# A change to a kernel

A Trainium2 kernel in raw Bass. Each change is traced through the code before it is run; then its result is given, and at the end why.

## The inputs

From the reference program:

~~~python
D_MODEL = 2048
BATCH = 1
SEQ = 512
DEPTH = 1
DEC_BATCH = 1
DEC_SEQ = 32
PAST_LEN = 512
CHUNK = 64
Q_BLOCK = 128
SB_HEAD_DIM = 128
SB_WIDTH = D_MODEL // 2
SB_HEADS = SB_WIDTH // SB_HEAD_DIM
RW_HEAD_DIM = 64
RW_WIDTH = D_MODEL // 2
RW_HEADS = RW_WIDTH // RW_HEAD_DIM
RW_DECAY_RANK = 64
RW_A_RANK = 64
RW_GATE_RANK = 128
RW_PROJ = 3 * RW_WIDTH + RW_DECAY_RANK + RW_A_RANK + RW_GATE_RANK
RW_SPLITS = [RW_WIDTH, 2 * RW_WIDTH, 3 * RW_WIDTH, 3 * RW_WIDTH + RW_DECAY_RANK,
             3 * RW_WIDTH + RW_DECAY_RANK + RW_A_RANK]
N_BRANCH = 2
IN_PROJ = 3 * SB_WIDTH + RW_PROJ + N_BRANCH * D_MODEL
IN_SPLITS = [SB_WIDTH, 2 * SB_WIDTH, 3 * SB_WIDTH, 3 * SB_WIDTH + RW_PROJ,
             3 * SB_WIDTH + RW_PROJ + D_MODEL]
PEER_HEADS = 8
PEER_NKEYS = 128
PEER_EXPERTS = PEER_NKEYS * PEER_NKEYS
PEER_QDIM = 256
PEER_HALF = PEER_QDIM // 2
PEER_TOPK = 16
PEER_TOKEN_BLOCK = 128
RMS_EPS = 1e-6
GN_EPS = 64e-5
~~~

The reference program's inputs, by name, type and shape:

~~~text
x_prompt: float32 [1, 512, 2048]
x_sample: float32 [1, 32, 2048]
cache_sb_k: float32 [1, 1, 512, 8, 128]
cache_sb_v: float32 [1, 1, 512, 8, 128]
state_rwkv_wkv: float32 [1, 1, 16, 64, 64]
state_rwkv_shift: float32 [1, 1, 1, 3328]
norm1_g: float32 [1, 2048]
w_in: float32 [1, 2048, 10496]
rw_mu: float32 [1, 3328]
rw_w0: float32 [1, 1024]
rw_w2: float32 [1, 64, 1024]
rw_a0: float32 [1, 1024]
rw_a2: float32 [1, 64, 1024]
rw_g2: float32 [1, 128, 1024]
rw_k_k: float32 [1, 1024]
rw_k_a: float32 [1, 1024]
rw_r_k: float32 [1, 16, 64]
rw_ln_g: float32 [1, 1024]
rw_ln_b: float32 [1, 1024]
w_branch_sb: float32 [1, 1024, 2048]
w_branch_rw: float32 [1, 1024, 2048]
w_out: float32 [1, 2048, 2048]
norm2_g: float32 [1, 2048]
peer_wq: float32 [1, 2048, 2048]
peer_k1: float32 [1, 128, 128]
peer_k2: float32 [1, 128, 128]
peer_u: float32 [1, 16384, 2048]
peer_v: float32 [1, 16384, 2048]
final_norm_g: float32 [2048]
~~~

## The kernel

This version passes the check below. Parts that the changes do not touch are left out, as marked.

~~~python
from contextlib import ExitStack
import numpy as np
import concourse.bass as bass
from concourse import mybir
F32 = mybir.dt.float32
F32R = mybir.dt.float32r
U32 = mybir.dt.uint32
I32 = mybir.dt.int32
ACT = mybir.ActivationFunctionType
ALU = mybir.AluOpType
AX_X = mybir.AxisListType.X
P = 128
D = 2048
KB = D // P
SEQ, DEC, PAST = 512, 32, 512
T = SEQ + DEC
H2 = T // 2
HEADS = 8
RW = 1024
PAIRS = RW // P
CH = 64
CHUNKS = SEQ // CH
# ... lines 23 to 28 left out
PH, NK, TOPK = 8, 128, 16
NEXP = NK * NK
TD = 416
# ... lines 32 to 38 left out
ZCOL = {3: 0, 1: 128, 2: 512, 0: 928}
# ... lines 40 to 43 left out
GBUF = 3
# ... lines 45 to 69 left out
class Sems:
    def __init__(self, nc, ctx):
        self.nc, self.ctx, self.known = nc, ctx, {}
    def __getitem__(self, name):
        if name not in self.known:
            self.known[name] = self.ctx.enter_context(self.nc.semaphore(name))
# ... lines 76 to 80 left out
    def __call__(self, instruction, wait=True):
# ... lines 82 to 88 left out
class Stream:
    def __init__(self, S, raw, hi, lo, base=0):
        self.S, self.raw, self.hi, self.lo, self.base = S, raw, hi, lo, base
        self.loaded = [S["w_loaded0"], S["w_loaded1"]]
        self.hi_done, self.split_done, self.used = S["w_hi"], S["w_split"], S["w_used"]
    def phase(self, base):
        return Stream(self.S, self.raw, self.hi, self.lo, base)
# ... lines 96 to 99 left out
    def load(self, sp, src, c, per=0, i=0):
        sp.wait_ge(self.split_done, 2 * per * i + 2 * (self.base + c) + 2)
# ... lines 102 to 105 left out
    def split_hi(self, act, c, per=0, i=0):
        act.wait_ge(self.loaded[c % 2], per * 8 * i + 16 * ((self.base + c) // 2 + 1))
        act.wait_ge(self.used, 2 * per * i + 2 * (self.base + c) + 2)
        act.activation(self.hi[:, c % 2, :], self.raw[:, c % 2, :], ACT.Copy).then_inc(self.hi_done, 2)
    def split_lo(self, pool, c, per=0, i=0):
        pool.wait_ge(self.hi_done, 2 * per * i + 2 * (self.base + c) + 2)
        pool.tensor_tensor(self.lo[:, c % 2, :], self.raw[:, c % 2, :], self.hi[:, c % 2, :].bitcast(F32),
                           ALU.subtract).then_inc(self.split_done, 2)
    def half(self, t, c, h):
        return t[:, c % 2, :].rearrange("p (k e n) -> p k e n", k=2, e=2)[:, :, h, :]
    def split_hi_half(self, act, c, h):
        if h == 0:
            act.wait_ge(self.loaded[c % 2], 16 * ((self.base + c) // 2 + 1))
        act.wait_ge(self.used, 2 * (self.base + c) + h + 1)
        act.activation(self.half(self.hi, c, h), self.half(self.raw, c, h), ACT.Copy).then_inc(self.hi_done, 1)
    def split_lo_half(self, pool, c, h):
        pool.wait_ge(self.hi_done, 2 * (self.base + c) + h + 1)
        pool.tensor_tensor(self.half(self.lo, c, h), self.half(self.raw, c, h), self.half(self.hi, c, h).bitcast(F32),
                           ALU.subtract).then_inc(self.split_done, 1)
    def ready(self, pe, c, per=0, i=0, half=1):
        pe.wait_ge(self.split_done, 2 * per * i + 2 * (self.base + c) + 5 + half)
    def wait_used(self, eng, c, per=0, i=0, half=1):
        eng.wait_ge(self.used, 2 * per * i + 2 * (self.base + c) + 5 + half)
class Rows:
    def __init__(self, S, A, u_d, ui, uo, before, halves, per, iters, ui_slots, uo_slots):
        self.A, self.u_d, self.ui, self.uo, self.halves, self.per = A, u_d, ui, uo, halves, per
# ... lines 132 to 139 left out
        self.after = (self.first + steps // halves, self.turned0 + self.ni + steps,
                      [self.loaded0[b] + 16 * (steps // self.ni) if b < self.ni else self.loaded0[b] for b in range(4)], self.stored_at)
# ... lines 142 to 145 left out
    def load(self, sp, c, i=0):
# ... lines 147 to 156 left out
    def store(self, sp, c, i=0):
        sp.wait_ge(self.turned, self.per * i + (self.turned0 + c + 1 + self.ni))
        block = row(self.u_d, (self.per // self.halves) * i + (self.first + c // self.halves))
# ... lines 160 to 167 left out
def product(pe, pieces, w_hi, w_lo, x_hi, x_lo, blocks, first=True, last=True):
    blocks = list(range(blocks) if isinstance(blocks, int) else blocks)
    for k in blocks:
        for w, x in ((w_hi, x_hi), (w_hi, x_lo), (w_lo, x_hi)):
            for n, out in enumerate(pieces):
                a = first and k == blocks[0] and w is w_hi and x is x_hi
                z = last and k == blocks[-1] and w is w_lo
                mm = pe.matmul(out, w(k), x(k, n), start=a, stop=z)
        yield mm
def v_rows(A):
    return A["v"].rearrange("(g k p) (h n) -> g h p k n", k=2, p=P, h=2)
def build(nc, A, O):
    ctx = ExitStack()
    with ctx:
        S = Sems(nc, ctx)
        dram = lambda n, s: nc.dram_tensor(n, s, F32, kind="Internal").ap()
        gates_d = dram("gates_d", (2 * KB, P, T))
        o_d = dram("o_d", (KB, P, T))
        h_d = dram("h_d", (KB, P, T))
        g_d = dram("g_d", (GB_N, P, NK, GB_T))
        pre_d = dram("pre_d", (PRE, P, TD))
        u_d = dram("u_d", (NK, P, D))
        accs = ctx.enter_context(nc.psum_tensor("accs", [P, 4, 512], F32))
        acc = [accs[:, 2 * b:2 * b + 2, :] for b in range(2)]
        psS = ctx.enter_context(nc.psum_tensor("psS", [P, 2, 512], F32))
        psR = ctx.enter_context(nc.psum_tensor("psR", [P, 2, 512], F32))
        sball = lambda n, s, d=F32: ctx.enter_context(nc.sbuf_tensor(n, s, d))
# ... lines 195 to 201 stand in the diff
        base["experts"] = at
        with ExitStack() as front:
            sbf = lambda n, s, d=F32: front.enter_context(nc.sbuf_tensor(n, s, d))
            xh = sbf("xh", [P, KB, T], F32R)
            xl = sbf("xl", [P, KB, T], F32R)
            with ExitStack() as ctx1:
                X = ctx1.enter_context(nc.sbuf_tensor("X", [P, KB, T], F32))
                norm(nc, S, "n1", A, par, eps, psS, X, C_N1, src=lambda a, b: A["xT"][:, a:b, :], hi=xh, lo=xl, W=W,
                     ahead=[A["w_in"][0], A["w_in"][8]])
            rows = attention(nc, S, A, O, W.phase(0), [A["w_in"][48], A["w_in"][49]], acc, psS, psR, xh, xl, gates_d, o_d, u_d)
            rows = rwkv(nc, S, A, O, W.phase(base["rwkv"]), [A["w_br"][0], A["w_br"][1]], acc, psS, psR, xh, xl, par, eps, gates_d, o_d, u_d, rows)
        with ExitStack() as back:
            sbk = lambda n, s, d=F32: back.enter_context(nc.sbuf_tensor(n, s, d))
            hh, hl = sbk("hh", [P, KB, T], F32R), sbk("hl", [P, KB, T], F32R)
            load_h = lambda a, b: h_d[a:b].rearrange("k p t -> p k t")
            rows = mix(nc, S, A, W.phase(base["mix"]), [A["w_out"][0], A["w_out"][1]], acc, psS, psR, hh, hl, gates_d, o_d, u_d, rows)
            with ExitStack() as ctx2:
                X = ctx2.enter_context(nc.sbuf_tensor("X2", [P, KB, T], F32))
                out_projection(nc, S, A, W.phase(base["out"]), [A["w_q"][0], A["w_q"][1]], acc, psS, hh, hl, X, u_d, rows)
                norm(nc, S, "n2", A, par, eps, psS, X, C_N2, hi=hh, lo=hl, keep=load_h)
            IDX, GT = sbk("IDX", [P, P], U32), sbk("GT", [P, P])
# ... lines 223 to 229 stand in the diff
def norm(nc, S, tag, A, par, eps, ps, X, gain, src=None, hi=None, lo=None, out=None, W=None, ahead=(), keep=None):
    with ExitStack() as ctx:
        sb = lambda n, s, d=F32: ctx.enter_context(nc.sbuf_tensor(tag + n, s, d))
        SQ, RS, XT, ones = sb("SQ", [P, 2, T]), sb("RS", [P, T]), sb("XT", [P, 4, T]), sb("ones", [P, P])
        sem = lambda n: S[tag + n]
        block = ctx.enter_context(nc.Block())
        @block.sync
        def _(sp):
            if src is not None:
                for q in range(4):
# ... lines 240 to 242 left out
            for c, unit in enumerate(ahead):
                W.load(sp, unit, c)
            if keep is not None:
# ... lines 246 to 248 left out
            if out is not None:
# ... lines 250 to 255 left out
        def _(act):
            for k in range(0 if keep is not None else KB):
                if src is not None and k % 4 == 0:
                    act.wait_ge(sem(f"loaded{k // 4}"), 16)
                if k >= 2:
                    act.wait_ge(sem("summed"), k - 1)
                act.activation(SQ[:, k % 2, :], X[:, k, :], ACT.Square).then_inc(sem("square"), 1)
            if keep is None:
                act.wait_ge(sem("summed"), KB)
            act.wait_ge(sem("set"), 3 if tag == "n1" else 1)
            act.activation(RS[:, :].rearrange("p (h t) -> p h t", h=2), ps[:, :, 0:H2], ACT.Sqrt,
                           bias=eps[:, 0:1], scale=1.0 / D).then_inc(sem("square"), 1)
            for c in range(len(ahead)):
                W.split_hi(act, c)
            if hi is not None:
                for k in range(KB):
                    act.wait_ge(sem("scaled"), k + 2)
                    act.activation(hi[:, k, :], XT[:, k % 4, :], ACT.Copy).then_inc(sem("hi"), 1)
        def split_lo(eng, k):
            eng.wait_ge(sem("hi"), k + 1)
            eng.tensor_tensor(lo[:, k, :], XT[:, k % 4, :], hi[:, k, :].bitcast(F32), ALU.subtract).then_inc(sem(f"lo{k % 2}"), 1)
# ... lines 277 to 287 left out
        def _(pe):
# ... lines 289 to 291 left out
            for k in range(0 if keep is not None else KB):
# ... lines 293 to 296 left out
                mm.then_inc(sem("summed"), 1)
        @block.vector
        def _(dve):
# ... lines 300 to 305 left out
            dve.wait_ge(sem("square"), 1 if keep is not None else KB + 1)
            dve.reciprocal(RS[:, :], RS[:, :]).then_inc(sem("scaled"), 1)
            dve.wait_ge(sem("scaled"), 1)
            for k in range(KB + 2):
                if k < KB:
                    if k >= 4 and hi is not None:
                        dve.wait_ge(sem(f"lo{k % 2}"), (k - 4) // 2 + 1)
# ... lines 313 to 319 left out
def row(t, k):
    return t[k] if isinstance(k, int) else t[bass.ds(k, 1)].rearrange("a p n -> (a p) n")
def unit_product(pe, W, c, acc, xh, xl, per=0, i=0):
# ... lines 323 to 326 left out
def dense_product(pe, W, c, out, xh, xl, per=0, i=0):
# ... lines 328 to 331 left out
def attention(nc, S, A, O, W, ahead, acc, psS, psR, xh, xl, gates_d, o_d, u_d):
    with ExitStack() as ctx:
# ... lines 334 to 340 left out
        UI, UO = sb("at_UI", [P, 2, D]), sb("at_UO", [P, 2, D])
        TURNS = AT_ROWS // HEADS
        R = Rows(S, A, u_d, lambda b: UI[:, b, :], lambda b: UO[:, b, :], None, 1, TURNS, HEADS, 2, 2)
# ... lines 344 to 346 left out
        def z_at(kb, q0=None):
            b = bank_of[kb]
            lo = ZCOL[kb] - zcols[b].start
# ... lines 350 to 389 left out
        def _(pe):
# ... lines 391 to 393 left out
            with pe.Fori(0, HEADS) as i:
# ... lines 395 to 421 left out
                pe.transpose(psR[0:DEC, 1, 0:P], VT[:, SEQ:T], cst["ident"][:, :]).then_inc(S["vt_ready"], 1)
# ... lines 423 to 445 left out
        def _(act):
# ... lines 447 to 451 left out
            with act.Fori(0, HEADS) as i:
                act.wait_ge(S["at_o_read"], i + 1)
                act.wait_ge(S["kv_stored"], 32 * i + 16)
                for u, (dst, scale) in enumerate(((QT, SM_SCALE), (KT, 1.0), (VT, 1.0))):
                    W.wait_used(act, u, UNITS, i)
                    act.activation(dst[:, 0:T].rearrange("p (h t) -> p h t", h=2), acc[u % 2][:, :, 0:H2], ACT.Copy,
                                   scale=scale).then_inc(S["at_acc_free"], 1)
# ... lines 459 to 469 left out
                act.activation(NA[:, :], NA[:, :], ACT.Exp, scale=-1.0).then_inc(S["act_sp"], 1)
# ... lines 471 to 480 left out
                act.activation(VTM[0:DEC, 4, :], psR[0:DEC, 1, 0:P], ACT.Copy).then_inc(S["vtm_evac"], 1)
# ... lines 482 to 490 left out
            act.wait_ge(S["kv_stored"], 32 * HEADS + 16)
            act.wait_ge(S["gate_stored"], 16 * HEADS + 16)
            act.wait_ge(S["o_stored"], 16 * HEADS + 16)
        @block.vector
        def _(dve):
# ... lines 496 to 498 left out
            with dve.Fori(0, HEADS) as i:
# ... lines 500 to 503 left out
                for n, b in enumerate("ABC"):
                    ch(dve.scalar_tensor_tensor(SPL[:, zcols[b]], zbank[b], 0.0, NA[:, zcols[b]], ALU.max, ALU.add), wait=False)
# ... lines 506 to 523 left out
def rwkv(nc, S, A, O, W, ahead, acc, psS, psR, xh, xl, par, eps, gates_d, o_d, u_d, before):
    with ExitStack() as ctx:
# ... lines 526 to 546 left out
        LTR, MTR = sb("LTR", [P, 9, 2, CH]), sb("MTR", [P, 9, 2, CH])
# ... lines 548 to 550 left out
        UO = sb("rw_UO", [P, 2, D // 2])
# ... lines 552 to 555 left out
        TURNS = 2 * RW_ROWS // PAIRS
        R = Rows(S, A, u_d, lambda b: (LTR.rearrange("p a b n -> p (a b n)"), MTR.rearrange("p a b n -> p (a b n)"),
# ... lines 558 to 561 left out
        both = lambda t: t.rearrange("p (h t) -> p h t", h=2)
        rows = lambda hh: slice(CH * hh, CH * hh + CH)
        bank = lambda n: psR[:, n % 2, :]
# ... lines 565 to 619 left out
        def _(pe):
# ... lines 621 to 634 left out
            with pe.Fori(0, PAIRS) as i:
                def gates():
# ... lines 637 to 703 left out
                for n, slots in ((4, range(0, 4)), (5, range(4, 8)), (6, (8,))):
                    slot(n)
                    pass_waits()
                    at = 256 if n == 6 else 0
# ... lines 708 to 801 left out
                last = chain + CHUNKS
# ... lines 803 to 818 left out
        def _(act):
# ... lines 820 to 824 left out
            def evacuate(c, per, i, ready):
# ... lines 826 to 828 left out
                act.activation(EX[:, S0 + 1:S0 + 1 + DEC], acc[c % 2][:, 1, SEQ - H2:H2], ACT.Copy).then_inc(S["rw_acc_free"], 1)
# ... lines 830 to 839 left out
            def gate(i, u):
# ... lines 841 to 843 left out
                act.activation(both(GB[:, :]), acc[c % 2][:, :, 0:H2], ACT.Sigmoid).then_inc(S["rw_acc_free"], 1)
                act.wait_ge(S["rw_acc_free"], UNITS * i + c + 3)
                act.dma_start(gates_d[bass.ds(3 * i + GATE0 + u, 1)].rearrange("a p n -> (a p) n"), GB[:, :]).then_inc(S["rw_gate_stored"], 16)
            with act.Fori(0, PAIRS) as i:
# ... lines 848 to 859 left out
                act.activation(PP[:, :], CC[:, :], ACT.Exp, scale=-KAPPA).then_inc(S["rw_decay"], 1)
                act.activation(SG[:, :], SG[:, :], ACT.Exp, scale=-KAPPA).then_inc(S["rw_decay"], 1)
                act.wait_ge(S["rw_decay"], 4 * i + 1)
                act.activation(CC[:, :], CC[:, :], ACT.Exp, scale=KAPPA).then_inc(S["rw_decay"], 1)
# ... lines 864 to 866 left out
                act.activation(T1[:, :], KM[:, 0:E], ACT.Square, scale=col("k_k")).then_inc(S["rw_square"], 1)
# ... lines 868 to 871 left out
                for t in range(5):
                    act.wait_ge(S["rw_tm"], 5 * i + t + 1)
                    if t == 0:
                        for b in (2, 3):
                            act.wait_ge(R.stored[b], 64 * (TURNS // 4) * i + (R.stored0[b] + 64 * (TURNS // 4) + 64))
# ... lines 877 to 887 left out
                act.activation(both(SG[:, :]), psS[:, :, 0:EH], ACT.Sqrt, bias=eps[:, 1:2],
                               scale=1.0 / CH).then_inc(S["rw_s_free"], 1)
# ... lines 890 to 892 left out
                act.dma_start(o_d[bass.ds(HEADS + i, 1), :, 0:SEQ].rearrange("a p n -> (a p) n"), RM[:, 0:SEQ]).then_inc(S["rw_stored"], 16)
                act.dma_start(o_d[bass.ds(HEADS + i, 1), :, SEQ:T].rearrange("a p n -> (a p) n"), RM[:, S0:S0 + DEC]).then_inc(S["rw_stored"], 16)
# ... lines 895 to 898 left out
            act.wait_ge(S["rw_gate_stored"], 48 * PAIRS + 16)
            act.wait_ge(S["rw_stored"], 64 * PAIRS + 32)
        @block.vector
        def _(dve):
# ... lines 903 to 913 left out
            def mix(ch, dst, mu, at, ready):
# ... lines 915 to 922 left out
            with dve.Fori(0, PAIRS) as i:
# ... lines 924 to 990 left out
                rs(dve.tensor_tensor(tt18, tt18, over(eye, 18), ALU.add), wait=False)
# ... lines 992 to 1016 left out
                for q in range(2):
                    ps = ready(p + 5 + q)
                    o = chunks(AR[:, 1, 0:SEQ], q)
                    rs(dve.tensor_tensor(o, o, slots(ps[:, 0:256], 4), ALU.add), wait=False)
                    read(dve.tensor_copy(chunks(AR[:, 0, 0:SEQ], q), slots(ps[:, 256:512], 4)))
                for q in range(2):
                    ps = ready(p + 7 + q)
                    rs(dve.tensor_tensor(DI[:, q:8:2, :], slots(ps[:, 0:256], 4), over(eye, 4), ALU.add), wait=False)
# ... lines 1025 to 1030 left out
                rs(dve.tensor_tensor(AR[:, 1, smp], AR[:, 1, smp], ps[:, 0:DEC], ALU.add), wait=False)
                rs(dve.tensor_copy(AR[:, 0, smp], ps[:, 64:64 + DEC]), wait=False)
                rs(dve.tensor_tensor(DI[:, 8, :], ps[:, 128:192], eye, ALU.add), wait=False)
# ... lines 1034 to 1036 left out
                for c in range(CHUNKS):
                    ps = ready(chain + c)
                    if c == 0:
                        rs(dve.scalar_tensor_tensor(SF[:, :], ps[:, CH:2 * CH], send, K0[:, 8, :], ALU.mult, ALU.add), wait=False)
                        rs(dve.tensor_tensor(YY[:, S0:S0 + DEC], ps[:, 2 * CH:2 * CH + DEC], AR[:, 0, S0:S0 + DEC], ALU.add), wait=False)
# ... lines 1042 to 1050 left out
                dve.scalar_tensor_tensor(both(T1[:, :]), psS[:, :, 0:EH], -1.0 / CH, both(YY[:, :]), ALU.mult,
                                         ALU.add).then_inc(S["rw_s_free"], 1)
# ... lines 1053 to 1060 left out
def mix(nc, S, A, W, ahead, acc, psS, psR, mh, ml, gates_d, o_d, u_d, before):
    with ExitStack() as ctx:
# ... lines 1063 to 1065 left out
        N = 2
        flat_of = OF.rearrange("p a t -> p (a t)")
        part = lambda n: lambda b: flat_of[:, n * (D // 2):(n + 1) * (D // 2)]
        R = Rows(S, A, u_d, part(0), part(1), before, 2, N, KB // N, 1, 1)
# ... lines 1070 to 1073 left out
        def _(sp):
# ... lines 1075 to 1078 left out
            def block_pair(i, last):
                for u in range(N):
                    sp.wait_ge(S["mx_sum"], N * i + u + 1)
                    for g in range(2):
                        sp.dma_start(G[:, u, g, :], row(gates_d, N * i + u + KB * g)).then_inc(S[f"mx_gates{u}"], 16)
# ... lines 1084 to 1124 left out
        def _(dve):
# ... lines 1126 to 1131 left out
            with dve.Fori(0, KB // N) as i:
                for u in range(N):
# ... lines 1134 to 1140 left out
                    dve.tensor_tensor(MX[:, u, :], g[:, 0, :], g[:, 1, :], ALU.add).then_inc(S["mx_sum"], 1)
# ... lines 1142 to 1147 left out
def out_projection(nc, S, A, W, ahead, acc, psS, mh, ml, X, u_d, before):
    with ExitStack() as ctx:
        sb = lambda n, s, d=F32: ctx.enter_context(nc.sbuf_tensor(n, s, d))
        SQ, ones = sb("wo_SQ", [P, 2, T]), sb("wo_ones", [P, P])
        UI, UO = sb("wo_UI", [P, 3, D]), sb("wo_UO", [P, 3, D])
        N = 2
        R = Rows(S, A, u_d, lambda b: UI[:, b, :], lambda b: UO[:, b, :], before, 1, 3, KB // N, 3, 3)
# ... lines 1155 to 1208 left out
        def _(dve):
# ... lines 1210 to 1214 left out
            with dve.Fori(0, KB // N) as i:
                for u in range(N):
# ... lines 1217 to 1220 left out
                    dve.tensor_tensor(h, acc[u][:, :, 0:H2], h, ALU.add).then_inc(S["wo_sum"], 1)
def retrieval(nc, S, A, W, ahead, acc, psS, psR, hh, hl, IT, IDX, GT, pre_d):
    with ExitStack() as ctx:
# ... lines 1224 to 1227 left out
        V, I = sb("V", [P, 5, 2, TOPK]), sb("I", [P, 5, 2, TOPK], U32)
# ... lines 1229 to 1235 left out
        N = 2
# ... lines 1237 to 1244 left out
        def _(sp):
# ... lines 1246 to 1253 left out
            def blocks(i, last):
                for u in range(2):
                    W.load(sp, ahead[u] if last else row(A["u"], N * i + u + 2), U0 + u + 2, N, i)
                for u in range(2):
                    sp.wait_ge(S["tk_q"], N * i + U0 + u + 3)
                    sp.dma_start(row(pre_d, N * i + u), GEL[:, u, :]).then_inc(S[f"tk_kept{u}"], 16)
# ... lines 1260 to 1262 left out
            for u in range(2):
                sp.wait_ge(S[f"tk_kept{u}"], 16 * (TAIL // 2) + 16)
# ... lines 1265 to 1304 left out
        def _(act):
# ... lines 1306 to 1310 left out
            with act.Fori(0, PH) as i:
                for u in range(N):
                    W.wait_used(act, u, N, i)
                    act.activation(halves(QT[:, u, :]), acc[u][:, :, 0:H2], ACT.Copy).then_inc(S["tk_q"], 1)
# ... lines 1315 to 1320 left out
            def blocks(i):
                for u in range(2):
                    W.wait_used(act, U0 + u, N, i)
                    act.wait_ge(S[f"tk_kept{u}"], 16 * i + 16)
                    act.activation(GEL[:, u, :], acc[u][:, 0, 0:TD], ACT.Gelu).then_inc(S["tk_q"], 1)
# ... lines 1326 to 1338 left out
        def _(dve):
# ... lines 1340 to 1347 left out
            with dve.Fori(0, PH) as i:
# ... lines 1349 to 1368 left out
                for t in range(5):
                    n = rows(t)
                    add = dve.tensor_tensor(ca[0:n, t], V[0:n, t, 0, :].unsqueeze(2).to_broadcast([n, TOPK, TOPK]),
# ... lines 1372 to 1374 left out
                best16(lambda t: CA[0:rows(t), t, :], lambda t: CA2[0:rows(t), t, :], best,
                       lambda t, n: POS[0:rows(t), t, eight(n)], list(range(5)))
# ... lines 1377 to 1381 left out
                row = iota[:, 0:TOPK].unsqueeze(1).to_broadcast([P, TOPK, TOPK])
                for u, o in ((0, CA), (1, CA2)):
                    for t in range(5):
                        o3 = o[:, t, :].rearrange("p (k a) -> p k a", a=TOPK)
                        eq = dve.tensor_tensor(o3, PHF[:, t, u, :].unsqueeze(2).to_broadcast([P, TOPK, TOPK]), row, ALU.is_equal)
# ... lines 1387 to 1394 left out
                for u, o in ((0, CA), (1, CA2)):
                    got = dve.tensor_reduce(OUT[:, u, :, bass.ds(i, 1), :].rearrange("p t a k -> p t (a k)"),
                                            o.rearrange("p t (k a) -> p t k a", a=TOPK), AX_X, ALU.add)
# ... lines 1398 to 1401 left out
            flat = [P, 5 * PH, TOPK]
# ... lines 1403 to 1407 left out
            dve.tensor_reduce(total, g, AX_X, ALU.add).then_inc(S["tk_gate"], 1)
            dve.wait_ge(S["tk_gate"], 2)
            dve.reciprocal(total, total).then_inc(S["tk_gate"], 1)
            dve.wait_ge(S["tk_gate"], 3)
            dve.tensor_tensor(g, g, total.unsqueeze(2).to_broadcast(flat), ALU.mult).then_inc(S["tk_gate"], 1)
            picked = lambda a: OUT[:, a, 3].rearrange("p h k -> p (h k)")
            dve.scalar_tensor_tensor(IDX[:, :], picked(0), float(NK), picked(1), ALU.mult, ALU.add)
            dve.wait_ge(S["tk_gate"], 4)
            dve.tensor_copy(GT[:, :], picked(2)).then_inc(S["tk_gather"], 1)
# ... lines 1417 to 1424 stand in the diff
        iota = sb("gm_iota", [P, P])
        ONE = sb("ONE", [P, 3, 4, 2, P])
        STG = sb("STG", [P, 2, NK, GB_T])
        GEL = sb("GEL", [P, 2, TD])
        QUADS, N = GB_T // 4, 4
        STEPS = [2, 2, 3, 2, 3, 2, 3, 2, 3, 2, 3, 2, 3]
        ITER = GB_N // 2
        MIDDLE = QUADS // 2
        bank = lambda q: (psS, psR)[q % 4 // 2][:, q % 2, :]
# ... lines 1434 to 1437 left out
        def _(sp):
            sp.dma_start(iota[:, :], A["cst"][:, CST_AT["iota"][0]:CST_AT["iota"][0] + P]).then_inc(S["gm_cst"], 16)
            def token_block(i, par, last):
                for u in range(2):
                    c = 2 * par + u
                    W.load(sp, ahead[u] if last else row(A["u"], N * i + c + 2 + TAIL), c + 2, N, i)
                for u in range(2):
                    c = 2 * par + u
                    sp.wait_ge(S["gm_gelu"], N * i + c + 3)
                    sp.dma_start(row(pre_d, N * i + c + TAIL), GEL[:, u, :]).then_inc(S[f"gm_kept{u}"], 16)
                sp.wait_ge(S["gm_evac"], QUADS * (2 * i + par + 1) + 4)
                sp.dma_start(g_d[bass.ds(2 * i + par, 1)].rearrange("a p n t -> (a p) (n t)"),
# ... lines 1450 to 1455 left out
            for n in range(2):
                sp.wait_ge(S[f"gm_stored{n}"], 16 * ITER + 16)
                sp.wait_ge(S[f"gm_kept{n}"], 16 * GB_N + 16)
# ... lines 1459 to 1464 left out
        def _(dve):
            dve.wait_ge(S["gm_cst"], 16)
            with dve.Fori(0, GB_N) as i:
# ... lines 1468 to 1475 left out
        def _(pe):
            pe.sem_inc(S["gm_summed"], 3)
            with pe.Fori(0, ITER) as i:
# ... lines 1479 to 1486 left out
                for par in range(2):
                    for q in range(QUADS):
# ... lines 1489 to 1493 left out
                        for _ in range(STEPS[q]):
                            next(background)
                next(background, None)
        @block.scalar
        def _(act):
# ... lines 1499 to 1503 left out
            def token_block(i, par):
                def unit_done(u):
                    c = 2 * par + u
                    W.wait_used(act, c, N, i)
                    act.wait_ge(S[f"gm_kept{u}"], 16 * (2 * i + par) + 16)
                    act.activation(GEL[:, u, :], acc[c % 2][:, 0, 0:TD], ACT.Gelu).then_inc(S["gm_gelu"], 1)
                    W.split_hi(act, c + 2, N, i)
                act.wait_ge(S[f"gm_stored{par}"], 16 * i + 16)
                for q in range(QUADS):
# ... lines 1513 to 1515 left out
                    if q == MIDDLE:
                        unit_done(0)
                unit_done(1)
# ... lines 1519 to 1521 left out
def experts(nc, S, A, W, accs, psS, psR, H, load_h, hh, hl, IDX, GT, g_d, pre_d, u_d):
    with ExitStack() as ctx:
        sb = lambda n, s, d=F32: ctx.enter_context(nc.sbuf_tensor(n, s, d))
        G = sb("Ge", [P, 2, GB_N, 2, GB_T])
        GE = sb("GE", [P, 2, TD])
        chi, clo = sb("chi", [P, 2, 2, TD], F32R), sb("clo", [P, 2, 2, TD], F32R)
        R, Y = sb("R", [P, GBUF, D]), sb("Y", [P, D])
        HD, identr = sb("HD", [P, P]), sb("identr", [P, P], F32R)
        GROUPS = NK // 2
        N = 8
        v_units = v_rows(A)
# ... lines 1533 to 1550 stand in the diff
        def _(sp):
            def u_unit(c, i, k):
                W.load(sp, row(A["u"], k), c, N, i)
            def v_unit(c, i, group, half, per=N):
                src = v_units[group, half] if isinstance(group, int) else v_units[bass.ds(group, 1), half].rearrange("g p k n -> (g p) k n")
                W.load(sp, src, c, per, i)
            def gates(group, slot, count):
                sp.wait_ge(S["ex_coef"], count)
                src = g_d.rearrange("b p n t -> p b n t")
                if isinstance(group, int):
                    a = src[:, :, 2 * group:2 * group + 2, :]
                else:
                    a = src[:, :, bass.ds(2 * group, 2), :]
                sp.dma_start(G[:, slot].rearrange("p b n t -> p b (n t)"), a.rearrange("p b n t -> p b (n t)")).then_inc(S[f"ex_gates{slot}"], 16)
            def kept(group):
                for k in range(2):
                    sp.wait_ge(S["ex_gelu"], 2 * group + k + 1)
                    sp.dma_start(GE[:, k, :], row(pre_d, 2 * group + k)).then_inc(S[f"ex_kept{k}"], 16)
            a, w = CST_AT["ident"]
# ... lines 1570 to 1585 stand in the diff
                        W.load(sp, A["u"][PRE + h], C0 + h)
            with sp.Fori(0, FIRST // 2 - 1) as i:
                first_groups(i)
            first_groups(FIRST // 2 - 1, True)
            def groups(i, part=2):
                g = FIRST + 2 * i
                u_unit(C0 + 2, i, 2 * g + 2)
                u_unit(C0 + 3, i, 2 * g + 3)
                gates(g + 1, 1, 2 * g + 2)
                v_unit(C0 + 4, i, g, 0)
                v_unit(C0 + 5, i, g, 1)
                if part == 2:
                    u_unit(C0 + 6, i, 2 * g + 4)
                    u_unit(C0 + 7, i, 2 * g + 5)
                    gates(g + 2, 0, 2 * g + 4)
                c = C0 + (8 if part == 2 else 6)
                v_unit(c, i, g + 1, 0)
                v_unit(c + 1, i, g + 1, 1)
# ... lines 1604 to 1607 left out
        def _(pool):
            issued = [0]
            def gather(count):
                for _ in range(count):
                    n = issued[0]
                    if n == len(gathers):
                        return
                    kind, s = gathers[n]
                    pool.wait_ge(S["gx_done"], n + 1)
                    pool.indirect_dma_start(R[:, n % GBUF, :], None, u_d.rearrange("m e d -> (m e) d") if kind == "u" else A["v"],
                                            bass.IndirectOffsetOnAxis(IDX[:, s:s + 1], 0)).then_inc(S[f"gx_loaded{n % GBUF}"], 16)
                    issued[0] += 1
            def lo(c, h):
                if c < UNITS:
                    W.split_lo_half(pool, c, h)
# ... lines 1623 to 1661 stand in the diff
                    mm.then_inc(W.used, 1)
            def v_products(c, i, par, half, group, per=N):
# ... lines 1664 to 1681 stand in the diff
            for k in range(KB):
                for q in range(4):
                    out, one = accs[:, q, 32 * k:32 * k + 32], identr[:, 32 * q:32 * q + 32]
                    pe.matmul(out, hh[:, k, TD:T], one, start=k == 0, stop=False, skip_group_check=True)
                    mm = pe.matmul(out, hl[:, k, TD:T], one, start=False, stop=True, skip_group_check=True)
            mm.then_inc(S["ex_x"], 1)
            u_products(C0 + 1, 0, PRE + 1)
            def groups(i, part=2):
                g = FIRST + 2 * i
                u_products(C0 + 2, i, 2 * g + 2)
                u_products(C0 + 3, i, 2 * g + 3)
                v_products(C0 + 4, i, 0, 0, g)
                v_products(C0 + 5, i, 0, 1, g)
                if part == 2:
                    u_products(C0 + 6, i, 2 * g + 4)
                    u_products(C0 + 7, i, 2 * g + 5)
                else:
                    pe.wait_ge(S["gx_done"], GBUF + len(gathers))
                    for k in range(KB):
                        mm = pe.transpose(accs[:, k // 4, k % 4 * P:(k % 4 + 1) * P], Y[:, k * P:(k + 1) * P], identr[:, :].bitcast(F32))
                    mm.then_inc(S["ex_yt"], 1)
                c = C0 + (8 if part == 2 else 6)
                v_products(c, i, 1, 0, g + 1)
                v_products(c + 1, i, 1, 1, g + 1)
# ... lines 1706 to 1709 left out
        def _(act):
            act.sem_inc(S["ex_gelu"], 2)
            act.wait_ge(S["ex_cst"], 16)
            act.activation(identr[:, :], Y[:, 0:P], ACT.Copy).then_inc(S["ex_ident"], 1)
            def kept(count):
                g, k = count // 2, count % 2
                act.wait_ge(S[f"ex_kept{k}"], 16 * g + 16)
                act.wait_ge(S["ex_coef"], count + 1)
                act.activation(u_bank(count), GE[:, k, :], ACT.Copy).then_inc(S["ex_gelu"], 1)
            def coef_hi(count):
                act.wait_ge(S["ex_prod"], count + 1)
                act.activation(chi[:, count // 2 % 2, count % 2, :], u_bank(count), ACT.Copy).then_inc(S["ex_chi"], 1)
# ... lines 1722 to 1736 stand in the diff
                        a = act.activation(HD[:, m:m + 1], HD[:, m:m + 1], ACT.Copy, scale=GT[:, m:m + 1])
                    a.then_inc(S["gx_coef"], 1)
            for count in range(2):
                kept(count)
# ... lines 1741 to 1772 stand in the diff
            dve.sem_inc(S["ex_added"], 4)
            dve.sem_inc(S["gx_done"], GBUF)
            dve.wait_ge(S["ex_ident"], 1)
            def scale(count):
                par, k = count // 2 % 2, count % 2
                if k == 0:
                    dve.wait_ge(S[f"ex_gates{par}"], 16 * (count // 4) + 16)
                dve.wait_ge(S["ex_gelu"], count + 3)
                x = u_bank(count).rearrange("p (b t) -> p b t", b=GB_N)
                dve.tensor_tensor(x, x, G[:, par, :, k, :], ALU.mult).then_inc(S["ex_prod"], 1)
            def coef_lo(count):
# ... lines 1784 to 1791 stand in the diff
                        dve.wait_ge(S["ex_v"], 12 * group + 6 * half + d - d // 4 + 1)
# ... lines 1793 to 1813 stand in the diff
                        dve.wait_ge(S["gx_done"], GBUF + gathers.index(("v", x - 1)) + 1)
                        dve.scalar_tensor_tensor(Y[:, :], r, HD[:, x:x + 1], Y[:, :], ALU.mult, ALU.add).then_inc(S["gx_done"], 1)
            def coefficients(g):
                for count in (2 * g, 2 * g + 1):
                    scale(count)
                for count in (2 * g, 2 * g + 1):
                    coef_lo(count)
            coefficients(0)
            for g in range(FIRST):
                if g + 1 < FIRST:
                    coefficients(g + 1)
                for h in range(2):
                    add(h, 2 * g + h, g, 4)
            scale(PRE)
# ... lines 1828 to 1849 stand in the diff
                dve.tensor_tensor(h, accs[:, b, :].rearrange("p (k t) -> p k t", k=4), h, ALU.add)
            add(0, UNITS - 2, GROUPS - 1)
            add(1, UNITS - 1, GROUPS - 1)
def layout(x):
    c = np.ascontiguousarray
    f = lambda a: np.asarray(a)
    def blocks(w):
        k, n = w.shape
        return c(w.reshape(k // P, P, n // P, P).transpose(2, 1, 0, 3).reshape(n // P, P, k))
    def cols(v):
        return v.reshape(-1, P).T
    A = {}
# ... lines 1862 to 1865 left out
    A["cv"] = c(f(x["cache_sb_v"])[0, 0].reshape(4, P, HEADS, P).transpose(2, 1, 0, 3))
    w2a2 = np.concatenate([f(x["rw_w2"])[0], f(x["rw_a2"])[0]], axis=0)
    A["lora"] = c(np.stack([w2a2, f(x["rw_g2"])[0]], axis=1).reshape(P, 2, PAIRS, P).transpose(2, 0, 1, 3))
    A["s0T"] = c(f(x["state_rwkv_wkv"])[0, 0].transpose(0, 2, 1).reshape(PAIRS, P, CH))
    mu = f(x["rw_mu"])[0]
    per = {"mu_r": mu[0:RW], "mu_k": mu[RW:2 * RW], "mu_v": mu[2 * RW:3 * RW], "w0": x["rw_w0"][0],
           "a0": x["rw_a0"][0], "k_k": x["rw_k_k"][0], "k_a": x["rw_k_a"][0],
           "r_k": f(x["rw_r_k"])[0].reshape(-1), "ln_g": x["rw_ln_g"][0], "ln_b": x["rw_ln_b"][0]}
    pairs = np.stack([cols(f(per[n])) for n in PAR], axis=2).reshape(P, PAIRS * NPAR)
# ... lines 1875 to 1885 left out
OUTS = {"kT": (HEADS, P, T), "vT": (HEADS, P, T), "wkvp": (PAIRS, P, CH), "wkvs": (PAIRS, P, CH), "shift": (P, 26, 2), "yT": (P, KB, T)}
def kernel(**inputs):
# ... lines 1888 to 1891 left out
    A = {n: nc.dram_tensor("in_" + n, a.shape, F32, kind="ExternalInput").ap() for n, a in arrays.items()}
    O = {n: nc.dram_tensor("out_" + n, s, F32, kind="ExternalOutput").ap() for n, s in OUTS.items()}
# ... lines 1894 to 1902 left out
~~~

## The check

Each version is built for the chip and then run in the instruction-level simulator with its race detector on. The run must end, and the outputs must be finite and agree with the reference within bounds. A version can fail by a data race, a semaphore race, a deadlock, NaN or inf, wrong values, a read of memory that it has not written, or a refusal by the build. The simulator fills memory that was never written with NaN and refuses most reads of bytes that still belong to an earlier tile. The race detector takes semaphore waits and drains, with what follows from them, as order. Queue order serves between TensorE's matmuls and transposes, except in the row-tile case below; on another engine it does not order a compute instruction's write after an earlier compute instruction's read, whatever the distance. It also counts as data races, when nothing orders them, two engines on one PSUM bank and 32-partition quadrant, reads included; two matmuls from different row tiles of one tiling mode into one bank and quadrant; and two Pool instructions in which different Q7 cores both read or both write the same 16 partitions, the cores being counted from each operand's start partition. A wait on an engine's compute instruction covers its earlier compute instructions. Most reads of SBUF or PSUM bytes last written under another tensor's name are refused, padding included.

## Change 1, to the kernel above

~~~diff
--- before.py
+++ after.py
@@ -195,7 +195,7 @@
         par = sball("par", [P, NCOL])
         eps = sball("eps", [P, 2])
         W = Stream(S, sball("raw", [P, 2, D]), sball("whi", [P, 2, D], F32R), sball("wlo", [P, 2, D], F32R))
-        counts = {"attention": 4 * HEADS, "rwkv": 6 * PAIRS + 2, "mix": KB, "out": KB, "retrieval": 2 * PH + TAIL, "gates": PRE - TAIL}
+        counts = {"attention": 4 * HEADS, "rwkv": 6 * PAIRS + 2, "mix": KB, "out": KB, "retrieval": 2 * PH + TAIL, "gates": 2 * GB_N}
         base, at = {}, 0
         for name, count in counts.items():
             base[name], at = at, at + count
@@ -223,7 +223,7 @@
             with ExitStack() as picks:
                 IT = picks.enter_context(nc.sbuf_tensor("IT", [P, 3, TD], F32))
                 retrieval(nc, S, A, W.phase(base["retrieval"]), [A["u"][TAIL], A["u"][TAIL + 1]], acc, psS, psR, hh, hl, IT, IDX, GT, pre_d)
-                gate_matrix(nc, S, A, W.phase(base["gates"]), [v_rows(A)[0, 0], v_rows(A)[0, 1]], acc, psS, psR, hh, hl, IT, g_d, pre_d)
+                gate_matrix(nc, S, A, W.phase(base["gates"]), [A["u"][PRE - 2], A["u"][PRE - 1]], acc, psS, psR, hh, hl, IT, g_d, pre_d)
             H = sbk("H", [P, KB, T])
             experts(nc, S, A, W.phase(base["experts"]), accs, psS, psR, H, load_h, hh, hl, IDX, GT, g_d, pre_d, u_d)
             norm(nc, S, "nf", A, par, eps, psS, H, C_NF, out=O["yT"])
@@ -1417,8 +1417,9 @@
             dve.wait_ge(S["tk_gather"], 1)
 GB_T = 52
 GB_N = TD // GB_T
-TAIL = 8
-PRE = TAIL + 2 * GB_N
+TAIL = 10
+START = 2
+PRE = TAIL + 2 * GB_N + START
 def gate_matrix(nc, S, A, W, ahead, acc, psS, psR, hh, hl, IT, g_d, pre_d):
     with ExitStack() as ctx:
         sb = lambda n, s, d=F32: ctx.enter_context(nc.sbuf_tensor(n, s, d))
@@ -1533,18 +1534,22 @@
         block = ctx.enter_context(nc.Block())
         FIRST = PRE // 2
         ITER = (GROUPS - FIRST) // 2 - 1
-        C0 = 2 * FIRST
+        C0 = START + 2 * FIRST
         UNITS = C0 + 2 + N * ITER + 6
         u_bank = lambda c: psS[:, c % 2, 0:TD]
-        v_bank = lambda d, per: psR[:, d % 2, 0:TD] if per == N else accs[:, d % 4, 0:TD]
+        v_banks = [psR[:, 0, 0:TD], psR[:, 1, 0:TD], psS[:, 0, 0:TD]]
+        v_bank = lambda d, per: v_banks[d % 3] if per == N else accs[:, d % 4, 0:TD]
+        early = R[:, 2, 0:2 * TD].rearrange("p (k t) -> p k t", k=2)
         gathers, phases = [], []
         dotted = summed = 0
         for j in range(GROUPS - FIRST):
-            known = dotted
-            nv = min(known - summed, 2 + j % 2 if dotted < P else 5)
-            nu = min(5 - nv, P - dotted)
-            phases.append((dotted, nu, summed, nv, len(gathers)))
-            gathers += [("v", summed + n) for n in range(nv)] + [("u", dotted + n) for n in range(nu)]
+            in_u, in_v = 4, 2 if j else 0
+            nv = min(dotted - summed, 3 if dotted < P else in_u + in_v)
+            nu = min(in_u + in_v - nv, P - dotted)
+            us, vs = [("u", dotted + n) for n in range(nu)], [("v", summed + n) for n in range(nv)]
+            order = us[:1] + vs + us[1:]
+            phases.append((order[:in_u], order[in_u:], len(gathers)))
+            gathers += order
             dotted, summed = dotted + nu, summed + nv
         assert dotted == P and summed == P, (dotted, summed)
         @block.sync
@@ -1570,16 +1575,23 @@
             kept(0)
             gates(0, 0, 1)
             sp.dma_start(Y[:, 0:P], A["cst"][:, a:a + w]).then_inc(S["ex_cst"], 16)
+            for h in range(2):
+                v_unit(2 + h, 0, 0, h)
+            for k in range(START):
+                sp.wait_ge(S["ex_early"], k + 1)
+                sp.dma_start(row(pre_d, PRE - START + k), early[:, k, :]).then_inc(S["ex_early_kept"], 16)
             def first_groups(i, last=False):
+                if last:
+                    sp.wait_ge(S["ex_early_kept"], 16 * START)
                 kept(2 * i + 1)
                 gates(2 * i + 1, 1, 4 * i + 2)
                 for h in range(2):
-                    v_unit(2 + h, i, 2 * i + 1, h, 4)
+                    v_unit(START + 2 + h, i, 2 * i + 1, h, 4)
                 if not last:
                     kept(2 * i + 2)
                     gates(2 * i + 2, 0, 4 * i + 4)
                     for h in range(2):
-                        v_unit(4 + h, i, 2 * i + 2, h, 4)
+                        v_unit(START + 4 + h, i, 2 * i + 2, h, 4)
                 else:
                     gates(FIRST, 0, 2 * FIRST)
                     for h in range(2):
@@ -1623,39 +1635,33 @@
             for c in range(2, C0 + 2):
                 for h in range(2):
                     lo(c, h)
-                if c == 2:
+                if c == 6:
+                    pool.wait_ge(S["ex_early_kept"], 16 * START)
                     gather(GBUF)
-            gather(1)
-            lo(C0 + 2, 0)
-            gather(1)
-            lo(C0 + 2, 1)
-            gather(1)
-            lo(C0 + 3, 0)
-            gather(1)
-            lo(C0 + 3, 1)
-            gather(1)
-            for g in range(FIRST, GROUPS - 1):
-                c = C0 + 2 + 4 * (g - FIRST) + 2
-                gather(1)
-                lo(c, 0)
-                gather(1)
-                lo(c, 1)
-                gather(1)
-                lo(c + 1, 0)
-                gather(1)
-                lo(c + 1, 1)
-                gather(1)
-                for n in range(2):
-                    for h in range(2):
-                        lo(c + 2 + n, h)
+            for j, (in_u, in_v, _) in enumerate(phases):
+                c = C0 + 2 if j == 0 else C0 + 4 * j
+                for h in range(4):
+                    lo(c + h // 2, h % 2)
+                    gather(1 if h < len(in_u) else 0)
+                if j == 0:
+                    continue
+                lo(c + 2, 0)
+                gather(1 if in_v else 0)
+                lo(c + 2, 1)
+                lo(c + 3, 0)
+                gather(len(in_v) - 1 if in_v else 0)
+                lo(c + 3, 1)
             assert issued[0] == len(gathers)
         @block.tensor
         def _(pe):
-            def u_products(c, i, count):
-                pe.wait_ge(S["ex_coef"], count + 1)
+            def u_products(c, i, count=None):
+                if count is not None:
+                    pe.wait_ge(S["ex_coef"], count + 1)
+                    if c % 2 == 0:
+                        pe.wait_ge(S["ex_added"], 8 * count + 3)
                 for h in range(2):
                     W.ready(pe, c, N, i, h)
-                    for mm in product(pe, [u_bank(c)], lambda k: W.hi[:, c % 2, k * P:(k + 1) * P], lambda k: W.lo[:, c % 2, k * P:(k + 1) * P],
+                    for mm in product(pe, [psR[:, c % 2, 0:TD] if count is None else u_bank(c)], lambda k: W.hi[:, c % 2, k * P:(k + 1) * P], lambda k: W.lo[:, c % 2, k * P:(k + 1) * P],
                                       lambda k, n: hh[:, k, 0:TD], lambda k, n: hl[:, k, 0:TD],
                                       [*range(4 * h, 4 * h + 4), *range(4 * h + 8, 4 * h + 12)], first=h == 0, last=h == 1):
                         pass
@@ -1664,18 +1670,23 @@
                 if half == 0:
                     pe.wait_ge(S["ex_coef"], 2 * group + 4)
                 for d in range(8):
-                    n = 16 * group + 8 * half + d
+                    at = 8 * half + d
+                    n = 16 * group + at
                     if d % 4 == 0:
                         W.ready(pe, c, per, i, d // 4)
-                    pe.wait_ge(S["ex_added"], n + (3 if per == N else 1))
+                    if per == N and at == 2:
+                        pe.wait_ge(S["ex_coef"], 2 * group + 5)
+                    pe.wait_ge(S["ex_added"], n + 1 if per != N else n + 2 if at >= 3 else n - at + 4)
                     w = lambda t: lambda k: t[:, c % 2, k * 1024 + d * P:k * 1024 + (d + 1) * P]
                     x = lambda t: lambda k, n: t[:, par, k, :]
-                    for mm in product(pe, [v_bank(d, per)], w(W.hi), w(W.lo), x(chi), x(clo), 2):
+                    for mm in product(pe, [v_bank(at, per)], w(W.hi), w(W.lo), x(chi), x(clo), 2):
                         pass
                     mm.then_inc(W.used if d % 4 == 3 else S["ex_v"], 1)
+            for k in range(START):
+                u_products(k, 0)
             with pe.Fori(0, FIRST // 2) as i:
                 for c in range(4):
-                    v_products(c, i, c // 2, c % 2, 2 * i + c // 2, 4)
+                    v_products(START + c, i, c // 2, c % 2, 2 * i + c // 2, 4)
             u_products(C0, 0, PRE)
             pe.wait_ge(S["ex_added"], 16 * FIRST + 4)
             pe.wait_ge(S["ex_ident"], 1)
@@ -1722,15 +1733,19 @@
             def unit_done(c, gelu=False):
                 if c + 2 < UNITS:
                     W.split_hi_half(act, c + 2, 0)
+                if c < START:
+                    W.wait_used(act, c)
+                    act.activation(early[:, c, :], psR[:, c, 0:TD], ACT.Gelu).then_inc(S["ex_early"], 1)
                 if gelu:
                     W.wait_used(act, c)
                     act.activation(u_bank(c), u_bank(c), ACT.Gelu).then_inc(S["ex_gelu"], 1)
                 if c + 2 < UNITS:
                     W.split_hi_half(act, c + 2, 1)
             def gather_gelu(j):
-                s, n, _, nv, at = phases[j]
-                if n:
-                    act.wait_ge(S["gx_done"], GBUF + at + nv + n)
+                dots = [x for kind, x in phases[j][0] + phases[j][1] if kind == "u"]
+                if dots:
+                    s, n = dots[0], len(dots)
+                    act.wait_ge(S["gx_done"], GBUF + gathers.index(("u", dots[-1])) + 1)
                     act.activation(HD[:, s:s + n], HD[:, s:s + n], ACT.Gelu).then_inc(S["gx_gelu"], 1)
                     act.wait_ge(S["gx_gelu"], j + 1)
                     for m in range(s, s + n):
@@ -1741,32 +1756,32 @@
             act.wait_ge(S["ex_gates0"], 16)
             for q in range(4):
                 act.dma_start(H[:, 4 * q:4 * q + 4, :], load_h(4 * q, 4 * q + 4)).then_inc(S[f"ex_h{q}"], 16)
+            unit_done(0)
             for count in range(2):
                 coef_hi(count)
+            unit_done(1)
             for g in range(FIRST):
                 if g + 1 < FIRST:
                     for count in (2 * g + 2, 2 * g + 3):
                         kept(count)
                     for count in (2 * g + 2, 2 * g + 3):
                         coef_hi(count)
-                unit_done(2 * g)
-                unit_done(2 * g + 1)
+                unit_done(START + 2 * g)
+                unit_done(START + 2 * g + 1)
             unit_done(C0, True)
             coef_hi(PRE)
             unit_done(C0 + 1, True)
+            gather_gelu(0)
+            coef_hi(PRE + 1)
             for g in range(FIRST, GROUPS - 1):
                 c = C0 + 2 + 4 * (g - FIRST)
-                coef_hi(2 * g + 1)
                 unit_done(c, True)
-                if g == FIRST:
-                    gather_gelu(0)
                 coef_hi(2 * g + 2)
                 unit_done(c + 1, True)
+                coef_hi(2 * g + 3)
                 unit_done(c + 2)
+                unit_done(c + 3)
                 gather_gelu(g + 1 - FIRST)
-                if g == GROUPS - 2:
-                    coef_hi(2 * g + 3)
-                unit_done(c + 3)
         @block.vector
         def _(dve):
             dve.sem_inc(S["ex_coef"], 2)
@@ -1784,8 +1799,8 @@
                 par, k = count // 2 % 2, count % 2
                 dve.wait_ge(S["ex_chi"], count + 1)
                 dve.tensor_tensor(clo[:, par, k, :], u_bank(count), chi[:, par, k, :].bitcast(F32), ALU.subtract).then_inc(S["ex_coef"], 1)
-            def add(half, c, group, per=N):
-                for d in range(8):
+            def add(half, c, group, per=N, at=0, to=8):
+                for d in range(at, to):
                     if per != N and d % 4 == 0:
                         dve.wait_ge(S[f"ex_h{2 * half + d // 4}"], 16)
                     if d % 4 < 3:
@@ -1793,21 +1808,18 @@
                     else:
                         W.wait_used(dve, c, half=d // 4)
                     h = H[:, 8 * half + d, 0:TD]
-                    dve.tensor_tensor(h, v_bank(d, per), h, ALU.add).then_inc(S["ex_added"], 1)
+                    dve.tensor_tensor(h, v_bank(8 * half + d, per), h, ALU.add).then_inc(S["ex_added"], 1)
             def rows_of(j, a, b):
-                s, nu, t, nv, at = phases[j]
-                for m in range(a, min(b, nu + nv)):
+                in_u, in_v, at = phases[j]
+                for m, (kind, x) in list(enumerate(in_u + in_v))[a:b]:
                     n = at + m
                     r = R[:, n % GBUF, :]
                     dve.wait_ge(S[f"gx_loaded{n % GBUF}"], 16 * (n // GBUF) + 16)
-                    if m >= nv:
-                        x = s + m - nv
+                    if kind == "u":
                         dve.tensor_tensor_reduce(r, r, accs.rearrange("p b n -> p (b n)"), 1.0, 0.0, ALU.mult, ALU.add,
                                                  HD[:, x:x + 1]).then_inc(S["gx_done"], 1)
                     else:
-                        x = t + m
-                        if m == 0:
-                            dve.wait_ge(S["gx_coef"], 1 + max(p for p in range(j) if phases[p][1] and phases[p][0] <= t + nv - 1))
+                        dve.wait_ge(S["gx_coef"], 1 + next(p for p in range(j) if ("u", x) in phases[p][0] + phases[p][1]))
                         if x == 0:
                             dve.tensor_scalar(Y[:, :], r, HD[:, 0:1], None, ALU.mult).then_inc(S["gx_done"], 1)
                             continue
@@ -1828,22 +1840,24 @@
             dve.wait_ge(S["ex_x"], 1)
             rows_of(0, 0, 1)
             coef_lo(PRE)
-            rows_of(0, 1, 5)
+            rows_of(0, 1, 4)
+            scale(PRE + 1)
+            coef_lo(PRE + 1)
             for g in range(FIRST, GROUPS - 1):
                 j, c = g + 1 - FIRST, C0 + 2 + 4 * (g - FIRST)
-                scale(2 * g + 1)
-                rows_of(j, 0, 1)
-                coef_lo(2 * g + 1)
-                rows_of(j, 1, 3)
+                rows_of(j, 0, 3)
                 scale(2 * g + 2)
                 rows_of(j, 3, 4)
                 coef_lo(2 * g + 2)
+                scale(2 * g + 3)
+                add(0, c + 2, g, to=2)
+                coef_lo(2 * g + 3)
+                add(0, c + 2, g, at=2, to=5)
                 rows_of(j, 4, 5)
-                add(0, c + 2, g)
-                if g == GROUPS - 2:
-                    scale(2 * g + 3)
-                    coef_lo(2 * g + 3)
-                add(1, c + 3, g)
+                add(0, c + 2, g, at=5)
+                add(1, c + 3, g, to=2)
+                rows_of(j, 5, 6)
+                add(1, c + 3, g, at=2)
             dve.wait_ge(S["ex_yt"], 1)
             for b in range(4):
                 h = H[:, 4 * b:4 * b + 4, TD:T]
~~~

### Trace

1. Hunks in order.
- `counts["gates"]` becomes `2 * GB_N`.
- The ahead units of `gate_matrix` become u rows `PRE-2` and `PRE-1`.
- TAIL goes 8→10, START=2 is new, and PRE=10+16+2=28.
- In `experts`, C0 = START+2*FIRST. `v_banks` rotates psR0, psR1, psS0. `early` is a view of R slot 2. The gather phases are rebuilt.
- SP loads v group 0 itself, stores `early` to pre_d, and shifts its unit numbers by START.
- The Pool order of `lo` and `gather` changes.
- PE gets two early u products into psR, new `ex_added` and `ex_coef` waits, and v units shifted by START.
- ACT gets the early Gelu, shifted `unit_done` calls and a moved `coef_hi`.
- DVE gets `add` with `at`/`to`, a new `rows_of`, and a new order in the late loop.

2. Constants. FIRST=14, ITER=(64-14)//2-1=24, C0=30, UNITS=30+2+192+6=230. By hand: 2 early u units, 28 v units (2..29), u units 30 and 31, 49 groups of 4 (196), and the last two v units. That makes 230, so the totals agree.

3. Do the phase bases agree? Retrieval counts 16+10=26 units and gates 16. Gate_matrix works on u rows 10..25 and loads rows 26 and 27 ahead, which are units 0 and 1 of experts. `base["experts"]` is therefore the index of the first early u unit. All the counts are even, so slot parity holds. The retrieval loop bounds are left out.

4. Early units. PE writes `psR[:, c % 2, 0:TD]`, and its two `W.used` increments follow the halves. `unit_done(0)` on ACT has `W.wait_used(act, c)` before it reads psR0 and writes `early`, and SP waits on `ex_early`, k+1, before its store. The column split `[4h..4h+4, 4h+8..]` matches `half`. PE fills psR1 while ACT reads psR0, and those are different banks. This handoff is ordered.

5. Does the third gather overwrite `early`? Pool holds at c==6 on `ex_early_kept` ≥ 32, the full total of the two stores. SP also waits for 32 before `kept(13)`, which reads rows 26 and 27. The two stores share a semaphore, but both waits ask for the whole sum, so a partial count cannot satisfy them. That closes both accesses.

6. Unit numbering in the first 14 groups.
- SP: `v_unit(2 + h, 0, 0, h)` gives group 0 units 2 and 3.
- PE: `v_products(START + c, ...)` gives group 0 units 2 and 3.
- ACT: `unit_done(START + 2 * g)`.
- DVE: the loop between the diff's hunks is unaltered: `add(h, 2 * g + h, g, 4)`. The hunks cover old lines 1793-1813 and then start again at 1828, both sides of the gap being offset by 12, so the call stands. For group 0 it passes c=0 and 1.

7. Does the wrong c matter in `add`? It serves in `W.wait_used(dve, c, half=d // 4)` for d=3 and d=7; the other d use `ex_v`, which is counted by group. Take g=0, h=0, d=3. DVE waits for used ≥ 2*base+5. With the pre-credit of 4, this is met when early unit 0 finishes its first half. The product it needs, PE unit 2 at d=3, increments used to 2*(base+2)+5 = 2*base+9. The wait is four increments too low.

8. Does something else order that read? Before d=3, DVE has `ex_v` ≥ 3, which covers products 0, 1 and 2 only. The H wait, `ex_h0`, concerns the load of H. `coefficients(1)` comes earlier and depends on ACT's `kept` and `coef_hi`, which do not need product 3. PE's own `ex_added` ≥ n+1 for n=3 is 4, the initial credit, so PE does not wait for DVE either. Nothing orders PE's six matmuls into `accs[:, 3, 0:TD]` against DVE's read of that bank.

9. Is the overlap real in time? Product 3 streams 6×416 columns: at the warm 2.4 GHz that is about 1040 ns, and longer cold. DVE's add at d=2 takes roughly (416+151)/0.96 ≈ 590 ns by the fp32 two-tensor figure, then d=3 may start while PE is still in bank 3. The Trainium skill's PSUM page says TensorE writing and VectorE reading one bank and quadrant at once is a collision. d=7 has the same gap.

10. A middle and last trip: for g=7, h=1, c passed is 15 while the PE unit is 17; for g=13, h=1, 27 against 29. The gap is always two units. From g=1 on, `coefficients(g + 1)` follows ACT's wait on the previous group's units, which still does not cover the current product.

11. The late loop. `u_products` now waits on `ex_added` ≥ 8*count+3 for even c. For count=28 this is 227, and 14 groups give 4+224=228, so it passes. For count=30 (c=32, g=14) it is 243. `v_products(C0 + 4, ...)` for group 14 is issued after this u product on PE, so at most 228 adds have been counted. DVE reaches `add(0, c + 2, g, to=2)` only after `scale(30)`, which needs the Gelu of that same u product. This is a cycle: PE would stop there for ever.

12. Other late lines. At `at == 2`, `ex_coef` ≥ 2*group+5 means `coef_lo(2g+2)` is done, so psS0 is free of coefficients. For at≥3, n+2 lets a bank be reused after its add of n-3 (4+n-3+1=n+2). These counts hold.

13. Ranking. The unordered read in step 8 is met in the first expert group, on every schedule, since the semaphore graph has no edge there. The hang in step 11 is certain too but lies 14 groups later. The forecast is a data race between PE and DVE on accs bank 3, with the deadlock behind it.

Verdict before the run: it fails with a data race (chance of passing: 2 in 100).

### Result

The version failed with a data race.

~~~text
PsumBankConflict: PSUM bank conflict (core 0): DVE READ(accs) and the earlier PE WRITE(accs) both use PSUM bank 3, partitions 0-31, and nothing orders them: the earlier instruction is PE instruction #19144 and engine DVE is only synchronized with PE instructions through #19138.
Prior Instruction I-10726 :  PE Matmult out=[dt.float32@accs_set+1536:[[2048, 128], [1, 416]]] in=[dt.float32r@chi_set+416:[[1664, 128], [1, 416]], dt.float32r@wlo_set+1408:[[4096, 128], [1, 128]]] start_tensor_calc=False stop_tensor_calc=True tile_size=(128, 128) tile_position=(0, 0)  update:S[w_used]++1
Current Instruction I-14158 : DVE TensorTensor wait:S[w_used]>=317 out=[dt.float32@H_set+1632:[[8704, 128], [1, 416]]] in=[dt.float32@accs_set+1536:[[2048, 128], [1, 416]], dt.float32@H_set+1632:[[8704, 128], [1, 416]]] op=AluOpType.add  update:S[ex_added]++1
~~~

## Trying a fix

Steps 7 and 8 found it: DVE's `S[w_used]>=317` is 2*156+5 and product 3 needs 321, so `add` must pass unit START+2*g+h. Step 11's 243 at count 30 is mended to 227; group 63's wait for `ex_coef` 131, where 130 is the total, is dropped.

~~~diff
--- before.py
+++ after.py
@@ -1659,5 +1659,5 @@
                     pe.wait_ge(S["ex_coef"], count + 1)
                     if c % 2 == 0:
-                        pe.wait_ge(S["ex_added"], 8 * count + 3)
+                        pe.wait_ge(S["ex_added"], 8 * count - 13)
                 for h in range(2):
                     W.ready(pe, c, N, i, h)
@@ -1675,5 +1675,5 @@
                     if d % 4 == 0:
                         W.ready(pe, c, per, i, d // 4)
-                    if per == N and at == 2:
+                    if per == N and at == 2 and not (isinstance(group, int) and group == GROUPS - 1):
                         pe.wait_ge(S["ex_coef"], 2 * group + 5)
                     pe.wait_ge(S["ex_added"], n + 1 if per != N else n + 2 if at >= 3 else n - at + 4)
@@ -1836,5 +1836,5 @@
                     coefficients(g + 1)
                 for h in range(2):
-                    add(h, 2 * g + h, g, 4)
+                    add(h, START + 2 * g + h, g, 4)
             scale(PRE)
             dve.wait_ge(S["ex_x"], 1)
~~~

The unit offset makes DVE wait for its own product. The bound 8*count-13 asks for add 14 of group count/2-2, the last reader of psS bank 0, which DVE reaches without the new u product. Group 63 has no later coefficient in that bank, so it needs no such wait. The remaining risk is the left-out last call: the exemption holds only if its group is a plain integer, which is likely. Another hidden order fault is possible. Chance of passing: 82 in 100.

The patched version passed the check.

The run confirms that the three edits together pass; none was run alone, and nothing was run on a chip. They cure the faults: DVE waits for the product it reads, and the two altered PE waits ask for counts that can be reached. The change keeps its order of work. The account of the bound 8*count-13 needs one correction: for counts 28 and 30, add 14 of group count/2-2 reads `accs`, which groups below 14 use, so it is the last reader of psS bank 0 only from count 32 on. The exemption guessed that the left-out last call gives `v_products` a plain integer group; the pass bears this out, since PE would otherwise stop there.

## Why change 1 failed

What DVE waits for must cover the product that it reads. The rule is applied to this code: `v_products(START + c, ...)` numbers the products, and DVE's count must follow it. Before the change, group units started at 0, so `2 * g + h` was right.

A counted wait must also be reachable without the work it holds back. That rule covers both PE waits.

A chip would be harmed by the early read: DVE may take the sum before it is complete, and by the PSUM page the overlap raises `PSUM_COLLISION` with wrong data.

The trace in hindsight. The forecast was right. Steps 6 to 8 decided it, with the right pair, bank and arithmetic.

Step 12 is false in "These counts hold": DVE gives `ex_coef` 2 in advance and 128 from `coef_lo`, so the `at == 2` wait of group 63 could not be met and PE would hang. This was not run by itself. The patched version exempts that group.

Step 11's hang is sound by the code, but it was not run by itself either. The patched version's bound for count 30 lies one below the 228 that is reachable there, and at count 32 it asks 243, which is add 14 of group 14. The first failure bears out step 6's inference that the `add` call stood unaltered.

To carry over. When units are put in front of a shared numbered stream, check every engine's unit argument, including calls the diff leaves alone. For a new counted wait, compare its trips with the total the semaphore can reach by then: the last, the first, and the ones just after it, since count 28 passed here and count 30 did not.
